# A change to a kernel

A Trainium2 kernel in raw Bass. Each change is traced through the code before it is run; then its result is given, and at the end why.

## The inputs

From the reference program:

~~~python
D_MODEL = 1024
BATCH = 1
SEQ = 512
DEPTH = 1
N_MIXERS = 2
N_META = 16
FOX_HEADS = 16
FOX_HEAD_DIM = D_MODEL // FOX_HEADS
FOX_Q_BLOCK = 128
HGRN_EXPAND = 128
HGRN_HEADS = D_MODEL // HGRN_EXPAND
HGRN_DK = HGRN_EXPAND
HGRN_DV = D_MODEL // HGRN_HEADS
HGRN_CHUNK = 64
FFN_HIDDEN = -(-8 * D_MODEL // (3 * 256)) * 256
N_FOX = (DEPTH + N_MIXERS - 1) // N_MIXERS
N_HGRN = DEPTH // N_MIXERS
EPS = 1e-6
GLA_HEADS = 4
GLA_DK = D_MODEL // 2 // GLA_HEADS
GLA_DV = D_MODEL // GLA_HEADS
GLA_GATE_RANK = 16
GLA_GATE_TAU = 16.0
GLA_CHUNK = 64
GLA_IN = 2 * GLA_HEADS * GLA_DK + GLA_HEADS * GLA_DV + GLA_GATE_RANK + GLA_HEADS * GLA_DV
MLA_HEADS = 8
MLA_NOPE = 128
MLA_ROPE = 64
MLA_V = D_MODEL // MLA_HEADS
MLA_Q_LORA = D_MODEL // 4
MLA_KV_LORA = D_MODEL // 8
MLA_IN = MLA_Q_LORA + MLA_KV_LORA + MLA_ROPE
MLA_SCALE = (MLA_NOPE + MLA_ROPE) ** -0.5
ROPE_THETA = 10000.0
Q_BLOCK = 128
MOE_GROUPS = 8
MOE_PER_GROUP = 8
MOE_EXPERTS = MOE_GROUPS * MOE_PER_GROUP
def setup_inputs(seed=0):
    out = dict(first_inputs(seed))
    for name, value in second_inputs(seed + 1).items():
        if name != "x":
            out[name + "_2"] = value
    return out
def setup_inputs(seed=0):
    import zlib
    import numpy as np
    out = dict(_drawn_inputs(seed))
    spreads = {}
    factors = {'attn_norm': 3.454, 'fox_q_norm': 5.936, 'fox_k_norm': 4.235, 'ffn_norm': 4.125}
    for name, (base, spread) in spreads.items():
        noise = np.random.default_rng([zlib.crc32(name.encode()), seed]).standard_normal(out[name].shape)
        drawn = base * np.exp(spread * noise) if base else spread * noise
        out[name] = __import__('jax').numpy.asarray(drawn.astype(out[name].dtype))
    for name, factor in factors.items():
        out[name] = (out[name] * factor).astype(out[name].dtype)
    return out
~~~

## The kernel

This version passes the check below. Parts that the changes do not touch are left out, as marked.

~~~python
from contextlib import ExitStack
import concourse.bass as bass
from concourse import mybir
F32 = mybir.dt.float32
F32R = mybir.dt.float32r
I32 = mybir.dt.int32
U32 = mybir.dt.uint32
ALU = mybir.AluOpType
ACT = mybir.ActivationFunctionType
AX = mybir.AxisListType.X
P = 128
EPS = 1e-6
NEG = -1e30
W_SLOTS = 2
CK_SLOTS = 4
# ... lines 16 to 21 left out
        self.eng, self.sem, self.n = eng, sem, 0
# ... lines 23 to 27 left out
    def link(self, ins):
        self.inc(ins)
        self.wait()
# ... lines 31 to 33 left out
def program(nc, x, meta_tokens, attn_norm, ffn_norm, final_norm, fox_w_in, fox_b_f, fox_q_norm, fox_k_norm,
            fox_w_out, ffn_w_in, ffn_w_out, attn_norm_2, ffn_norm_2, final_norm_2, gla_w_in, gla_w_gate,
            gla_b_gate, gla_out_norm, gla_w_o, moe_w_group, moe_w_expert, moe_w1, moe_w3, moe_w2, out):
    _, SEQ, D = x.shape
    META = meta_tokens.shape[0]
    T = SEQ // P
    KD = D // P
    HEADS = fox_b_f.shape[1]
    HD = D // HEADS
    HA = HD + 2
    FH = ffn_w_out.shape[1]
    FT = FH // P
    GH = 4
    GK = gla_w_gate.shape[2] // GH
    GV = gla_out_norm.shape[1]
    RANK = gla_w_gate.shape[1]
    QK = GH * GK
    CH = 64
# ... lines 52 to 65 left out
    with ExitStack() as ctx:
        def sb(name, cols, dt=F32):
            return ctx.enter_context(nc.sbuf_tensor(name, [P, cols], dt))
        def sem(name):
            return ctx.enter_context(nc.semaphore(name))
        ps = ctx.enter_context(nc.psum_tensor("ps", [P, 8 * 512], F32))
        def bank(b, n=1):
            return ps[:, b * 512:(b + n) * 512]
        def with_halves(name, cols, at, n):
            plain = sb(name, cols)
            return plain, nc.alloc_sbuf_tensor_at(name + "_halves", [P, n], F32R, offset=nc.sbuf_base - 4 * (cols - at))
        wring, wsplit = with_halves("wring", W_SLOTS * 4096 + CK_SLOTS * 1024, W_SLOTS * 4096, CK_SLOTS * 1024)
        big, bigr = with_halves("big", 16384, 0, 16384)
        xres_t = sb("xres", T * D)
        hT_t, hTr = with_halves("hT", KD * SEQ, 0, KD * SEQ)
        xn_t = sb("xn", T * D)
# ... lines 82 to 93 stand in the diff
        strict = sb("strict", P)
        ones = sb("ones", P)
        amask = sb("amask", P)
        gmask = sb("gmask", P)
        ss = sb("ss", 8)
        rstd = sb("rstd", 8)
        ssq = sb("ssq", 9 * HEADS)
        rsq = sb("rsq", 9 * HEADS)
        zf = sb("zf", 5 * HEADS)
# ... lines 103 to 107 left out
        rinv = sb("rinv", 64)
        decay = sb("decay", GH * NCH)
        ssg = sb("ssg", 3 * GH * T)
        half = sb("half", 2 * GH)
        alrT = xn_t[:, 0:SEQ]
        reset = xn_t[:, SEQ:2 * SEQ]
        xres = xres_t[:, :].rearrange("p (t d) -> p t d", t=T)
# ... lines 115 to 121 stand in the diff
        metan = big[0:META, D:2 * D]
        at = [0]
        def part(n):
            at[0] += n
            return arena[:, at[0] - n:at[0]]
        qa = [part(T * HA).rearrange("p (t d) -> p t d", t=T) for _ in range(2)]
        ka = [part(T * HA).rearrange("p (t d) -> p t d", t=T) for _ in range(2)]
        kam = [part(HA) for _ in range(2)]
        QT = [part(SEQ) for _ in range(2)]
        KT = [part(META + SEQ) for _ in range(2)]
        Pb = [part(META + SEQ) for _ in range(3)]
# ... lines 133 to 138 stand in the diff
        act_h = [bigr[:, f * SEQ:(f + 1) * SEQ] for f in range(FA)]
        act_l = [bigr[:, (FA + f) * SEQ:(FA + f + 1) * SEQ] for f in range(FA)]
        hTl_first = [bigr[:, (k // 2) * 4 * D + 3 * D + (k % 2) * SEQ:(k // 2) * 4 * D + 3 * D + (k % 2 + 1) * SEQ] for k in range(KD)]
        hTl_later = [bigr[:, 12288 + k * SEQ:12288 + (k + 1) * SEQ] for k in range(KD)]
        qT = big[:, 0:2048].rearrange("p (h s) -> p h s", h=GH)
        kT = big[:, 2048:4096].rearrange("p (h s) -> p h s", h=GH)
        gz = big[:, 4096:6144].rearrange("p (h s) -> p h s", h=GH)
# ... lines 146 to 154 left out
        St = arena[:, 4096:6144].rearrange("p (h b v) -> p h b v", h=GH, b=2)
        s_w = [sem(f"weights_in_{i}") for i in range(W_SLOTS)]
        s_hi = sem("chunk_high_half")
        s_lo = sem("chunk_low_half")
        s_ck = sem("chunk_used")
        s_hf = sem("halves_summed")
        s_act = sem("hidden_split")
# ... lines 162 to 168 stand in the diff
        s_pool = sem("pool_self")
        s_ms = sem("mean_square_ready")
        s_pw = sem("root_taken")
        s_dve = sem("dve_self")
        s_act = sem("act_self")
        s_ss = sem("squares_summed")
        s_xn = sem("normed")
        s_tp = sem("transposed")
        s_tpA = sem("transposed_out_act")
        s_tpD = sem("transposed_out_dve")
        s_mB = sem("proj_done")
        s_eA = sem("proj_out_act")
        s_eD = sem("proj_out_dve")
        s_mg = sem("gate_proj_done")
# ... lines 183 to 186 left out
        s_rs = sem("head_rstd")
        s_hr = sem("head_roots")
# ... lines 189 to 257 left out
        W0 = fox_w_in[0].rearrange("(k p) n -> p k n", p=P)
        WO = fox_w_out[0].rearrange("(k p) n -> p k n", p=P)
        WI = ffn_w_in[0].rearrange("(k p) n -> p k n", p=P)
        W2 = ffn_w_out[0].rearrange("(k p) n -> p k n", p=P)
        WG = gla_w_in[0].rearrange("(k p) n -> p k n", p=P)
        WGO = gla_w_o[0].rearrange("(k p) n -> p k n", p=P)
        tiles, tile_at, tile_ready, tile_release = [], {}, {}, {}
        slot_count = [0] * W_SLOTS
# ... lines 266 to 277 stand in the diff
                    chunks.append((name, c) if cols == 512 else (name, None))
                    if ends is None or c < k - 1 and cols == 512:
                        n_ck[0] += 1
# ... lines 281 to 306 stand in the diff
        wo_end = len(chunks)
        n_ck[0] -= CK_SLOTS - 1
        n_out = 8
        halves = [(0, FA), (FA, FT)]
        out_tiles = {}
        for f0, f1 in halves:
            for j in range(f0 // 2, f1 // 2):
                add_tile(f"in{j}", 512, [(0, KD, 0, WI[:, :, j * 256:(j + 1) * 256]),
                                         (0, KD, 256, WI[:, :, FH + j * 256:FH + (j + 1) * 256])], ends=(s_mH, 2 * (j + 1)))
            for j in range(2):
                n_out += 4
                out_tiles[f0, j] = []
                for a in range(f0, f1, 8):
                    n = min(8, f1 - a)
                    add_tile(f"out{j}_{a}", 512, [(0, n, 0, W2[:, a:a + n, j * 512:(j + 1) * 512])],
                             ends=(s_mO, n_out) if a + n == f1 else None)
# ... lines 323 to 326 left out
        for name, c0, n in (("a", 2 * QK + D, 1), ("q", 0, 1), ("k", QK, 1), ("v", 2 * QK, 2), ("r", 2 * QK + D + RANK, 2)):
            for j in range(n):
# ... lines 329 to 333 left out
                cols = RANK if name == "a" else 512
                parts = [(0, KD, 0, WG[:, :, c0 + j * 512:c0 + j * 512 + cols])]
# ... lines 336 to 342 left out
        for j in range(2):
            add_tile(f"gwo{j}", 512, [(0, KD, 0, WGO[:, :, j * 512:(j + 1) * 512])],
                     ends=(s_mO, n_out + 4 * (j + 1)))
# ... lines 346 to 352 left out
        def chunk_views(c):
            name, k = chunks[c]
            src = tile_at[name] if k is None else tile_at[name][:, k, :]
            o = (c % CK_SLOTS) * 1024
            if k is None:
                n = src.shape[1] * src.shape[2]
                return (src,) + tuple(wsplit[:, o + i * 512:o + i * 512 + n].rearrange("p (k n) -> p k n", k=src.shape[1]) for i in range(2))
            return src, wsplit[:, o:o + 512], wsplit[:, o + 512:o + 1024]
        for end in (wo_end, ffn_end, len(chunks)):
            last_together(end)
# ... lines 363 to 369 stand in the diff
            if c == attn_end:
                act.wait_ge(s_mg, 2 * T)
            if c == gla_end:
                act.wait_ge(s_mr, 2 * T)
            act.copy(hi, src).then_inc(s_hi, 1)
        def low_half(pool, c):
            src, hi, lo = chunk_views(c)
            pool.wait_ge(s_hi, c + 1)
            pool.tensor_tensor(lo, src, hi, ALU.subtract).then_inc(s_lo, 1)
        F_ACT = [2 * KD - 1, 2 * KD + 5, 3 * KD + 1, 3 * KD + 5]
        F_POOL = [2 * KD + 4, 3 * KD, 3 * KD + 4]
# ... lines 381 to 385 left out
        def evacs(units, u):
            return sum(v[3] == units[u][3] for v in units[:u + 1])
# ... lines 388 to 446 left out
        sidx = sb("sidx", E_SLOTS, I32)
        @block.sync
        def _(sp):
            for t in range(T):
                sp.dma_start(xres[:, t, :], x[0, t * P:(t + 1) * P, :]).then_inc(s_x[t], 16)
            for w, (slot, dmas, release) in enumerate(tiles):
# ... lines 453 to 459 stand in the diff
                    sp.wait_ge(s_gu, last)
                for g, src in enumerate((W1, W3)):
                    sp.dma_start(w13[:, g, :, :].rearrange("p k n -> p (k n)"), src[e]).then_inc(s_e13[j], 16)
            def down_in(e, j, last=None):
                _, w2 = eslot(j)
                if last is not None:
                    sp.wait_ge(s_my, last)
                sp.dma_start(w2.rearrange("p k n -> p (k n)"), WW2[e]).then_inc(s_e2[j], 16)
# ... lines 468 to 470 left out
            sp.wait_ge(s_go, GH * T)
            sp.dma_start(rtw[:, :, 0:GROUPS], moe_w_group[0].rearrange("(k p) n -> p k n", p=P)).then_inc(s_rtw, 16)
            sp.dma_start(rtw[:, :, GROUPS:NR], moe_w_expert[0].rearrange("(k p) n -> p k n", p=P)).then_inc(s_rtw, 16)
# ... lines 474 to 476 left out
            sp.wait_ge(*tile_release["gwo0"])
            gate_up_in(2, 2)
            sp.wait_ge(*tile_release["gwo1"])
            gate_up_in(3, 3)
            sp.wait_ge(s_mO, out_done)
            gate_up_in(4, 4)
            gate_up_in(5, 5)
            sp.wait_ge(s_rt, 1)
            for e in range(2, 5):
                down_in(e, e)
            sp.wait_ge(s_hnd, 16 * T)
            sp.wait_ge(s_tab, 1)
# ... lines 489 to 494 left out
            sp.wait_ge(s_tabs, 2)
            n_over = sp.value_load(ovf_i[0:1, SPILL:SPILL + 1], min_val=0, max_val=SPILL)
            with sp.If(n_over > 0):
                with sp.Fori(0, n_over) as i:
                    sp.wait_ge(s_my, i + EXPERTS)
# ... lines 500 to 502 left out
            sp.wait_ge(s_fin, 1)
            for t in range(T):
                sp.wait_ge(s_fin, t + 1)
                sp.dma_start(out[0, t * P:(t + 1) * P, :], xres[:, t, :]).then_inc(s_out, 16)
            sp.wait_ge(s_out, 16 * T)
# ... lines 508 to 529 stand in the diff
                squared[0] += 1
                wait(act, s_ss, n - 1)
# ... lines 532 to 553 stand in the diff
                act.activation(scr[n % 2][0:rows, :], src, ACT.Square).then_inc(s_sqh, 1)
            def proj_out(tile):
                for u, (name, j, t, eng) in enumerate(unitsB):
                    if eng == "A" and (name, j) == tile:
# ... lines 558 to 590 stand in the diff
                act.wait_ge(s_qkt, 3 * h + i + 1)
                if h >= 2 and i == 0:
                    act.wait_ge(s_S, T * (h - 1))
                dst, gain, n = ((QT[h % 2][0:HA, :], qgain, SEQ), (KT[h % 2][0:HA, META:META + SEQ], kgain, SEQ),
                                (KT[h % 2][0:HA, 0:META], kgain, META))[i]
                act.activation(dst, bank(QB)[0:HA, 0:n], ACT.Copy, scale=gain[0:HA, :]).then_inc(s_qkA, 1)
# ... lines 597 to 604 left out
            def pt_out(s):
# ... lines 606 to 610 left out
                act.copy(PT[s % 2][:, P:P * (i + 2)], ps[:, PTB + P:PTB + P * (i + 2)]).then_inc(s_ptA, 1)
            act.wait_ge(s_rs, 9)
# ... lines 613 to 622 left out
            for t in range(T):
                act.wait_ge(s_eg, T + t + 1)
                act.activation(qkvg[:, t, 3 * D:], qkvg[:, t, 3 * D:], ACT.Sigmoid).then_inc(s_sig, 1)
# ... lines 626 to 652 left out
            def gla_proj_out(kind):
                for u, (name, j, t, eng) in enumerate(unitsG):
                    if name == kind:
                        act.wait_ge(s_mG, u + 1)
                        if name == "q":
                            act.activation(qT[:, t, :], bank(u % 8), ACT.Copy, scale=float(GK) ** -0.5).then_inc(s_gA, 1)
                        else:
                            act.activation(gz[:, t, :], bank(u % 8), ACT.Identity, bias=bgate[:, t:t + 1]).then_inc(s_gA, 1)
            def factors(h):
                act.wait_ge(s_gdv, 3 * h + 1)
                act.activation(tmp1, tmp1, ACT.Exp).then_inc(s_gac, 1)
                act.wait_ge(s_gac, 7 * h + 1)
                act.activation(tmp1, tmp1, ACT.Ln, bias=1.0).then_inc(s_gac, 1)
# ... lines 666 to 668 left out
                act.activation(Ex[0], D1, ACT.Exp, scale=1 / TAU).then_inc(s_gac, 1)
                act.activation(Ex[1], D1, ACT.Exp, scale=-1 / TAU).then_inc(s_gac, 1)
                act.activation(Ex[2], gg[:, h, :], ACT.Exp, scale=1 / TAU).then_inc(s_gac, 1)
                act.activation(Ex[3], D2, ACT.Exp, scale=1 / TAU).then_inc(s_gac, 1)
                act.activation(decay[:, h * NCH:(h + 1) * NCH].rearrange("p (c a) -> p c a", a=1),
                               gg[:, h, :].rearrange("p (c s) -> p c s", c=NCH)[:, :, CH - 1:CH],
                               ACT.Exp, scale=1 / TAU).then_inc(s_gac, 1)
# ... lines 676 to 683 left out
            for h in range(GH):
                act.wait_ge(s_gU, 2 * h + 1)
                act.copy(kst[:, h, :, :], bank(h).rearrange("p (t d) -> p t d", t=T)).then_inc(s_kst, 1)
# ... lines 687 to 707 left out
            act.activation(xw[:, T:2 * T], xw[:, T:2 * T], ACT.Exp).then_inc(s_rte, 1)
            def xT_out(b, j):
                act.wait_ge(s_mx1, b + 1)
                wait(act, s_gu, b - 1)
                act.copy(xeT[j % 2].rearrange("p k c -> p (k c)"), bank(j % 2)[:, 0:KD * C]).then_inc(s_mxA, 1)
# ... lines 713 to 717 left out
            def y_out(b, j):
# ... lines 719 to 721 left out
                act.copy(ye[j % 2][:, 0:512], bank(6 + j % 2)[0:C, :]).then_inc(s_myA, 1)
# ... lines 723 to 739 left out
            with act.If(n_over > 0):
                with act.Fori(0, n_over) as i:
                    act.wait_ge(s_mx1, i + (EXPERTS + 1))
                    act.copy(xeT[0].rearrange("p k c -> p (k c)"), bank(0)[:, 0:KD * C]).then_inc(s_mxA, 1)
# ... lines 744 to 748 left out
                    act.copy(ye[0][:, 0:512], bank(6)[0:C, :]).then_inc(s_myA, 1)
# ... lines 750 to 753 left out
        def _(pe):
            def transposes(n, ready, added=0):
                if added:
                    pe.wait_ge(s_res, added)
                for t in range(T):
                    pe.wait_ge(*ready(t))
                    for k in range(KD):
                        last = pe.transpose(bank(k)[:, t * P:(t + 1) * P], xn[:, t, k * P:(k + 1) * P], ident[:, :])
# ... lines 762 to 768 stand in the diff
                return pe.matmul(out, lhs[0], rhs[0], start=False, stop=stop)
            def chunk(name, k):
                c = chunk_at[name] + (k or 0)
                pe.wait_ge(s_lo, c + 1)
                return chunk_views(c)[1:]
# ... lines 774 to 813 stand in the diff
                for t in range(T):
                    o = b[:, t * H:(t + 1) * H]
                    pe.matmul(o, ones[0:META, :], zf[0:META, T * H:(T + 1) * H], start=True, stop=False)
                    for j in range(t):
                        pe.matmul(o, ones[:, :], zf[:, j * H:(j + 1) * H], start=False, stop=False)
# ... lines 819 to 840 stand in the diff
            banks_free(unitsB, s_eA, s_eD)
            NS = HEADS * T
            def qk(h, i):
                if i == 0:
                    pe.wait_ge(s_stage, h + 1)
# ... lines 846 to 883 left out
            def gate_step(s):
# ... lines 885 to 894 left out
                if k == KD - 1:
                    last.then_inc(s_mg, 1)
# ... lines 897 to 932 left out
            def out_projection(n, name):
                for j in range(2):
                    output_sums(j, [(f"{name}{j}", k, (hTh[k], hTl_later[k]), (lambda k=k: halves_ready(n, k)) if j == 0 else lambda: None)
                                    for k in range(KD)],
                                lambda: pe.wait_ge(s_tpD, KD * (n + 1) + 1) if j else None, together=j == 1)
# ... lines 938 to 995 left out
            for c in range(NCH):
                t, r = divmod(c, 2)
                rows = slice(r * CH, (r + 1) * CH)
                for h in range(GH):
# ... lines 1000 to 1005 left out
                    if r == 0:
                        if t >= 2:
                            pe.wait_ge(s_go, (t - 2) * GH + (h | 1) + 1)
                        last = pe.matmul(o, atm[:, h, t, :], gv[:, t, h * GV:(h + 1) * GV], start=(h % 2 == 0), stop=False,
                                         skip_group_check=True)
# ... lines 1011 to 1062 left out
            def A(b, j, n):
# ... lines 1064 to 1139 left out
        def _(dve):
# ... lines 1141 to 1145 left out
            def tp_out(n, gain):
                for k in range(KD):
                    dve.wait_ge(s_tpA, KD * n + k + 1)
                    lo = (hTl_later if n else hTl_first)[k]
                    if gain is not None:
                        dve.scalar_tensor_tensor(out=lo, in0=bank(k), scalar=gain[:, k:k + 1], in1=hTh[k], op0=ALU.mult,
                                                 op1=ALU.subtract).then_inc(s_tpD, 1)
                    else:
                        dve.tensor_tensor(lo, bank(k), hTh[k], ALU.subtract).then_inc(s_tpD, 1)
            def whole_hT(lows, which=range(KD)):
                for k in which:
                    dve.tensor_tensor(hT[:, k, :], hTh[k], lows[k], ALU.add).then_inc(s_hf, 1)
            def normed_tile(t, n_ss):
# ... lines 1159 to 1189 stand in the diff
                    dve.wait_ge(s_eD, evacs(unitsB, u))
                    dve.scalar_tensor_tensor(out=zt[:, :], in0=zf[:, :], scalar=-1.0, in1=zf[:, :], op0=ALU.mult, op1=ALU.min).then_inc(s_lf, 1)
                    dve.wait_ge(s_lf, 3)
                    dve.scalar_tensor_tensor(out=zf[:, :], in0=zf[:, :], scalar=0.0, in1=zt[:, :], op0=ALU.min, op1=ALU.subtract).then_inc(s_lf, 1)
                elif name == "c":
                    n = T * H
                    me.link(dve.memset(cc[:, :], 0.0))
                    dve.tensor_copy(cc[:, 0:n], b[:, 0:n])
# ... lines 1198 to 1203 stand in the diff
                        dve.tensor_reduce(ssq[0:rows, n * H:(n + 1) * H], scr[n % 2][0:rows, :].rearrange("p (h d) -> p h d", h=H),
                                          AX, ALU.add).then_inc(s_rs, 1)
                    dve.wait_ge(s_rs, 9)
                    dve.tensor_scalar(ssq[:, :], ssq[:, :], 1.0 / HD, EPS, ALU.mult, ALU.add).then_inc(s_rs, 1)
                    dve.wait_ge(s_hr, 2)
                    me.link(dve.tensor_tensor(newton, rsq[:, :], rsq[:, :], ALU.mult))
# ... lines 1210 to 1221 stand in the diff
                i = s % T
                n = META + P * (i + 1)
                dve.wait_ge(s_S, s + 1)
                me.link(dve.tensor_tensor(sbank(s, n - P, n), sbank(s, n - P, n), amask[:, :], ALU.add))
                me.link(dve.tensor_reduce(mxn[:, s:s + 1], sbank(s, 0, n), AX, ALU.max))
                dve.tensor_scalar(mxn[:, 64 + s:65 + s], mxn[:, s:s + 1], -1.0, None, ALU.mult).then_inc(s_mx, 1)
            def attn_out(s):
# ... lines 1229 to 1231 left out
                dve.tensor_scalar(xn[:, i, h * HD:(h + 1) * HD], bank(OB)[:, 0:HD], rinv[:, s:s + 1], None, ALU.mult).then_inc(s_o, 1)
            def gate_out(g):
                j, t = divmod(g, T)
                dve.wait_ge(s_mg, g + 1)
                dve.tensor_copy(qkvg[:, t, 3 * D + j * 512:3 * D + (j + 1) * 512], bank(GB)).then_inc(s_eg, 1)
# ... lines 1237 to 1250 left out
            for t in range(T):
                dve.wait_ge(s_sig, t + 1)
                dve.tensor_tensor(xn[:, t, :], xn[:, t, :], qkvg[:, t, 3 * D:], ALU.mult).then_inc(s_og, 1)
# ... lines 1254 to 1264 left out
            def norm_tile(n_ss, n_res):
                def norm(t):
                    dve.wait_ge(s_res, n_res + T + t + 1)
                    dve.wait_ge(s_ss, n_ss + t + 1)
                    rms_scale(rstd[:, t:t + 1], ss[:, t:t + 1], D)
                    dve.tensor_scalar(xn[:, t, :], xres[:, t, :], rstd[:, t:t + 1], None, ALU.mult).then_inc(s_xn, 1)
# ... lines 1271 to 1273 left out
            def hidden_values(f0, f1):
                for f in range(f0, f1):
# ... lines 1276 to 1280 left out
                    dve.tensor_tensor(act_l[f - f0], prod[f % 2], act_h[f - f0], ALU.subtract).then_inc(s_act, 1)
            def second_input(t):
                dve.wait_ge(s_row, 16)
                dve.wait_ge(s_res, 16 + T + t + 1)
                dve.wait_ge(s_ss, 10 + NORMS.index((0, t)))
# ... lines 1286 to 1296 left out
            def gla_proj_out(kind, jj):
                for u, (name, j, t, eng) in enumerate(unitsG):
# ... lines 1299 to 1302 left out
                    if name == "a":
                        dve.tensor_copy(alrT[0:RANK, :], b[0:RANK, :]).then_inc(s_gD, 1)
# ... lines 1305 to 1521 left out
            def mean_square(t):
                dve.wait_ge(s_ss, 21 + t + 1)
# ... lines 1524 to 1537 left out
        def _(pool):
# ... lines 1539 to 1561 left out
            pool.memset(ss[:, 7:8], 0.0).then_inc(s_cst, 1)
            rooted = Count(pool, s_pw)
            def root(v):
                pool.wait_ge(s_ms, rooted.n + 1)
                rooted.inc(pool.tensor_tensor(v, v, half[0:v.shape[0], 0:v.shape[1]], ALU.pow))
# ... lines 1567 to 1574 stand in the diff
            low_halves(0, attn_end)
            H = HEADS
            pool.wait_ge(s_rs, 9)
            for b in range(2):
                me.inc(pool.memset(qa[b][:, :, HD:HD + 1], 1.0))
                me.inc(pool.memset(ka[b][:, :, HD + 1:HA], 1.0))
                me.inc(pool.memset(kam[b][0:META, HD + 1:HA], 1.0))
            me.wait()
            pool.wait_ge(s_hr, 3)
# ... lines 1584 to 1588 left out
            for h in range(H):
# ... lines 1590 to 1600 left out
                pool.tensor_copy(kam[b][0:META, HD:HD + 1], ncc[0:META, T * H + h:T * H + h + 1]).then_inc(s_stage, 1)
# ... lines 1602 to 1608 left out
            pool.dma_start(gainrow[:, :], ffn_norm_2.to_broadcast([P, D])).then_inc(s_row2, 16)
            pool.wait_ge(s_tp, KD * 4 + 1)
# ... lines 1611 to 1613 left out
            ends = [ffn_end + c for c in F_POOL] + [gla_end]
            for h in range(GH):
                low_halves(ends[h - 1] if h else ffn_end + CK_SLOTS, ends[h])
                if h == 0:
                    pool.wait_ge(s_gD, evacs(unitsG, kl))
# ... lines 1619 to 1623 left out
            for t in range(T):
                pool.wait_ge(s_er, 2 * t + 2)
                v = gr[:, t, :].rearrange("p (h n) -> p h n", h=GH)
                pool.tensor_tensor(v, v, outn[:, :].unsqueeze(1).to_broadcast([P, GH, GV]), ALU.mult).then_inc(s_gr, 1)
# ... lines 1628 to 1633 left out
            pool.dma_start(gainrow[:, :], final_norm_2.rearrange("(a n) -> a n", a=1).to_broadcast([P, D])).then_inc(s_row2, 16)
            pool.wait_ge(s_tp, KD * 5 + 1)
            small = dict(base=0, allow_small_or_imprecise_dtypes=True)
# ... lines 1637 to 1726 left out
def kernel(**inputs):
# ... lines 1728 to 1733 left out
    for name in _INS:
        a = _np.ascontiguousarray(inputs[name])
        arrays[f"in_{name}_dram"] = a
        args.append(nc.dram_tensor(f"in_{name}_dram", a.shape, _mybir.dt.from_np(a.dtype), kind="ExternalInput").ap())
    args.append(nc.dram_tensor("out_0_dram", inputs["x"].shape, _mybir.dt.float32, kind="ExternalOutput").ap())
# ... lines 1739 to 1741 left out
~~~

## The check

Each version is built for the chip and then run in the instruction-level simulator with its race detector on. The run must end, and the outputs must be finite and agree with the reference within bounds. A version can fail by a data race, a semaphore race, a deadlock, NaN or inf, wrong values, a read of memory that it has not written, or a refusal by the build. The simulator fills memory that was never written with NaN and refuses most reads of bytes that still belong to an earlier tile.

## Change 1, to the kernel above

~~~diff
--- before.py
+++ after.py
@@ -82,12 +82,12 @@
         mkv = sb("mkv", 2 * D)
         arena, hTm2 = with_halves("arena", 6144, 3328, 2 * KD * META)
         gainrow = sb("gainrow", D)
-        gcols = sb("gcols", 3 * KD)
+        NGAIN = 3 * KD + GH + 2
+        gcol = sb("gcol", NGAIN)
+        gcols, bgate = gcol[:, 0:3 * KD], gcol[:, 3 * KD:3 * KD + GH]
+        qgain, kgain = gcol[:, NGAIN - 2:NGAIN - 1], gcol[:, NGAIN - 1:NGAIN]
         outn = sb("outn", GV)
-        qgain = sb("qgain", 1)
-        kgain = sb("kgain", 1)
         bf = sb("bf", HEADS)
-        bgate = sb("bgate", GH)
         wgate = sb("wgate", QK)
         ident = sb("ident", P)
         tri = sb("tri", P)
@@ -115,7 +115,7 @@
         hT = wring[:, W_SLOTS * 4096:].rearrange("p (k s) -> p k s", k=KD)
         hTh = [hTr[:, k * SEQ:(k + 1) * SEQ] for k in range(KD)]
         xn = xn_t[:, :].rearrange("p (t d) -> p t d", t=T)
-        hTm = big[:, 2 * D:2 * D + KD * META].rearrange("p (k s) -> p k s", k=KD)
+        hTm = arena[:, 3584:3584 + KD * META].rearrange("p (k s) -> p k s", k=KD)
         hTm_h, hTm_l = (hTm2[:, i * KD * META:(i + 1) * KD * META].rearrange("p (k s) -> p k s", k=KD) for i in range(2))
         qkvg = big[:, :].rearrange("p (t n) -> p t n", t=T)
         metax = big[0:META, 0:D]
@@ -133,6 +133,8 @@
         PT = [part(5 * P) for _ in range(2)]
         scr = [arena[:, 4096:5120], arena[:, 5120:6144]]
         newton = arena[:, 4096:4096 + 9 * HEADS]
+        gain_rows = arena[0:NGAIN, 0:P]
+        fT = arena[0:HEADS, 1536:1536 + SEQ]
         sg = [arena[:, 0:512], arena[:, 512:1024]]
         prod = [arena[:, 1024:1536], arena[:, 1536:2048]]
         FA = FT // 4 * 2 + 2
@@ -162,7 +164,10 @@
         s_x = [sem(f"x_in_{t}") for t in range(T)]
         s_meta = sem("meta_in")
         s_small = sem("small_in")
-        s_gain = sem("first_gain_in")
+        s_gz = sem("gain_rows_zeroed")
+        s_gin = sem("gain_rows_in")
+        s_gT = sem("gain_rows_transposed")
+        s_gain = sem("gain_columns_ready")
         s_row = sem("gainrow_in")
         s_row2 = sem("later_gainrow_in")
         s_cst = sem("constants_made")
@@ -266,12 +271,12 @@
         chunks, chunk_at = [], {}
         released = []
         n_ck = [0]
-        def add_tile(name, cols, parts, release=None, ends=None):
+        def add_tile(name, cols, parts, release=None, ends=None, hold=None):
             w = len(tiles)
             slot = w % W_SLOTS
             k = max(a + n for a, n, _, _ in parts)
             view = wring[:, slot * 4096:slot * 4096 + k * cols].rearrange("p (k n) -> p k n", k=k)
-            slot_count[slot] += 16 * len(parts)
+            slot_count[slot] += 16 * (len(parts) if w else 2)
             if release is None:
                 chunk_at[name] = len(chunks)
                 for c in range(k if cols == 512 else 1):
@@ -281,26 +286,28 @@
                         released.append((s_ck, n_ck[0]))
                     else:
                         released.append(ends)
-                release = (s_lo, len(chunks))
+                release = hold or (s_lo, len(chunks))
             tiles.append((slot, [(view[:, a:a + n, c:c + s.shape[2]], s) for a, n, c, s in parts], release))
             tile_at[name], tile_ready[name], tile_release[name] = view, (s_w[slot], slot_count[slot]), release
         unitsB = []
-        for name, c0, n in (("k", D, 2), ("q", 0, 2), ("f", 4 * D, 1), ("v", 2 * D, 2), ("g", 3 * D, 2)):
-            for j in range(n):
-                if name == "f":
-                    unitsB.append((name, j, 0, "D"))
-                elif name == "v" and j == 1:
-                    unitsB.append(("c", 0, 0, "D"))
-                if name != "f":
-                    for t in range(T + (name in "kv")):
-                        if name != "g":
-                            unitsB.append((name, j, t, "AD"[t % 2]))
-                cols = HEADS if name == "f" else 512
-                parts = [(0, KD, 0, W0[:, :, c0 + j * 512:c0 + j * 512 + cols])]
-                if name == "g":
-                    add_tile(f"{name}{j}", cols, parts, release=(s_mg, T * (j + 1)))
-                else:
-                    add_tile(f"{name}{j}", cols, parts, ends=(s_mB, len(unitsB)))
+        for name, j in (("k", 0), ("f", 0), ("k", 1), ("q", 0), ("q", 1), ("v", 0), ("v", 1), ("g", 0), ("g", 1)):
+            c0 = {"q": 0, "k": D, "v": 2 * D, "g": 3 * D, "f": 4 * D}[name] + j * 512
+            cols = HEADS if name == "f" else 512
+            parts = [(0, KD, 0, W0[:, :, c0:c0 + cols])]
+            if name == "f":
+                unitsB += [("f", 0, 0, "D"), ("ft", 0, 0, "D")]
+                add_tile("f0", cols, parts, ends=(s_mB, len(unitsB) - 1))
+            elif name == "g":
+                add_tile(f"{name}{j}", cols, parts, release=(s_mg, T * (j + 1)))
+            else:
+                unitsB += [(name, j, t, "AD"[t % 2]) for t in range(T)]
+                ends = (s_mB, len(unitsB))
+                if name in "kv":
+                    unitsB.append((name, j, T, "A"))
+                add_tile(f"{name}{j}", cols, parts, ends=ends, hold=(s_mB, len(unitsB)) if name in "kv" else None)
+            if (name, j) == ("k", 1):
+                unitsB.append(("c", 0, 0, "D"))
+        first_of = {v[:2]: u for u, v in reversed(list(enumerate(unitsB)))}
         attn_end = len(chunks)
         for j in range(2):
             add_tile(f"wo{j}", 512, [(0, KD, 0, WO[:, :, j * 512:(j + 1) * 512])], ends=(s_mO, 4 * (j + 1)))
@@ -363,7 +370,9 @@
         def high_half(act, c):
             name, k = chunks[c]
             src, hi, _ = chunk_views(c)
-            if c == chunk_at[name]:
+            if c == 0:
+                act.wait_ge(s_w[0], 16)
+            elif c == 4 or c == chunk_at[name] and name != "k0":
                 act.wait_ge(*tile_ready[name])
             if c >= CK_SLOTS:
                 act.wait_ge(*released[c - CK_SLOTS])
@@ -453,7 +462,16 @@
                 if w >= W_SLOTS:
                     sp.wait_ge(*tiles[w - W_SLOTS][2])
                 for dst, src in dmas:
-                    sp.dma_start(dst, src).then_inc(s_w[slot], 16)
+                    if w == 0:
+                        for k in range(0, KD, 4):
+                            sp.dma_start(dst[:, k:k + 4, :], src[:, k:k + 4, :]).then_inc(s_w[slot], 16)
+                    else:
+                        sp.dma_start(dst, src).then_inc(s_w[slot], 16)
+                if w == W_SLOTS - 1:
+                    sp.dma_start(bf[:, :], fox_b_f.to_broadcast([P, HEADS])).then_inc(s_small, 16)
+                    sp.dma_start(outn[:, :], gla_out_norm.to_broadcast([P, GV])).then_inc(s_small, 16)
+                    sp.dma_start(wgate[0:RANK, :], gla_w_gate[0]).then_inc(s_small, 16)
+                    sp.dma_start(gainrow[:, :], final_norm.rearrange("(a n) -> a n", a=1).to_broadcast([P, D])).then_inc(s_row, 16)
             def gate_up_in(e, j, last=None):
                 w13, _ = eslot(j)
                 if last is not None:
@@ -508,22 +526,16 @@
         @block.scalar
         def _(act):
             me = Count(act, s_act)
-            small = [
-                (gcols[:, KD:2 * KD], ffn_norm[0].rearrange("(k p) -> p k", p=P)),
-                (gcols[:, 2 * KD:3 * KD], attn_norm_2[0].rearrange("(k p) -> p k", p=P)),
-                (qgain[0:HD, :], fox_q_norm.rearrange("a p -> p a")),
-                (kgain[0:HD, :], fox_k_norm.rearrange("a p -> p a")),
-                (bgate[:, :], gla_b_gate[0].rearrange("(k p) -> p k", p=P)),
-                (bf[:, :], fox_b_f.to_broadcast([P, HEADS])),
-                (outn[:, :], gla_out_norm.to_broadcast([P, GV])),
-                (wgate[0:RANK, :], gla_w_gate[0]),
-            ]
             act.dma_start(metax, meta_tokens).then_inc(s_meta, 16)
-            with nc.allow_non_contiguous_dma("small gains, once"):
-                act.dma_start(gcols[:, 0:KD], attn_norm[0].rearrange("(k p) -> p k", p=P)).then_inc(s_gain, 16)
-                for dst, src in small:
-                    act.dma_start(dst, src).then_inc(s_small, 16)
-            act.dma_start(gainrow[:, :], final_norm.rearrange("(a n) -> a n", a=1).to_broadcast([P, D])).then_inc(s_row, 16)
+            act.wait_ge(s_gz, 1)
+            rows = 0
+            for v, n in ((attn_norm, KD), (ffn_norm, KD), (attn_norm_2, KD), (gla_b_gate, GH)):
+                act.dma_start(gain_rows[rows:rows + n, :], v[0].rearrange("(k p) -> k p", p=P)).then_inc(s_gin, 16)
+                rows += n
+            act.dma_start(gain_rows[rows:rows + 1, 0:HD], fox_q_norm).then_inc(s_gin, 16)
+            act.dma_start(gain_rows[rows + 1:rows + 2, 0:HD], fox_k_norm).then_inc(s_gin, 16)
+            act.wait_ge(s_gz, 2)
+            act.activation(scr[1][0:1, 0:1], zf[0:1, 0:1], ACT.Square)
             squared = [0]
             def squares(n, t, src, rows=P):
                 n = squared[0]
@@ -532,22 +544,23 @@
                 act.activation(scr[n % 2][0:rows, :], src, ACT.Square, accum_out=ss[0:rows, t:t + 1]).then_inc(s_ss, 1)
             def tp_out(n, gain):
                 for k in range(KD) if n < 5 else range(0, KD, 2):
-                    act.wait_ge(s_tp, KD * n + (n > 0) + k + 1)
+                    if n == 0 and k in (4, 6):
+                        high_half(act, k // 2)
+                    act.wait_ge(s_tp, KD * n + 1 + k + 1)
                     act.activation(hTh[k] if n < 5 else hT[:, k, :], bank(k), ACT.Copy,
                                    scale=gain[:, k:k + 1] if gain is not None else 1.0).then_inc(s_tpA, 1)
             def high_halves(first, end, before):
                 for c in range(first, end):
                     before(c)
                     high_half(act, c)
+            act.wait_ge(s_meta, 16)
+            squares(0, T, metax, META)
             for t in range(T):
                 act.wait_ge(s_x[t], 16)
                 squares(0, t, xres[:, t, :])
-            act.wait_ge(s_meta, 16)
-            squares(0, T, metax, META)
-            high_halves(0, CK_SLOTS, lambda c: None)
-            act.wait_ge(s_gain, 16)
+            high_halves(0, 2, lambda c: None)
+            act.wait_ge(s_gain, 2)
             tp_out(0, gcols[:, 0:KD])
-            act.wait_ge(s_small, 16 * len(small))
             def headsq(n, src, rows=P):
                 if n >= 2:
                     act.wait_ge(s_rs, n - 1)
@@ -558,33 +571,36 @@
                         act.wait_ge(s_mB, u + 1)
                         o = {"q": 0, "k": D, "v": 2 * D}[name] + j * 512
                         if t == T:
-                            act.copy(mkv[0:META, o - D:o - D + 512], bank(u % 8)[0:META, :]).then_inc(s_eA, 1)
+                            for g in range(4):
+                                last = act.copy(mkv[0:META, o - D + g * P:o - D + (g + 1) * P], bank(u % 8)[32 * g:32 * g + META, 0:P])
+                            last.then_inc(s_eA, 1)
                         else:
                             act.copy(qkvg[:, t, o:o + 512], bank(u % 8)).then_inc(s_eA, 1)
-            q_end = chunk_at["f0"] - 1
+            v_at = chunk_at["v0"]
             def before_chunk(c):
                 for tile in (("k", 0), ("k", 1), ("q", 0), ("q", 1), ("v", 0)):
                     if chunk_at[f"{tile[0]}{tile[1]}"] + KD - 1 + CK_SLOTS == c:
                         proj_out(tile)
-                n = c - (q_end + CK_SLOTS + 1)
-                if n == 1:
+                if c == chunk_at["k1"] + KD - 1:
                     act.wait_ge(s_lf, 1)
                     act.activation(zt[:, :], zt[:, :], ACT.Exp).then_inc(s_lf, 1)
                     act.wait_ge(s_lf, 2)
                     act.activation(zt[:, :], zt[:, :], ACT.Ln, bias=1.0).then_inc(s_lf, 1)
+                n = c - (v_at + CK_SLOTS)
                 if n == 0:
-                    act.wait_ge(s_eA, sum(v[3] == "A" and v[0] in "qk" for v in unitsB))
-                    act.wait_ge(s_eD, sum(v[3] == "D" and v[0] in "qk" for v in unitsB))
-                n = c - (q_end + CK_SLOTS + 4)
+                    act.wait_ge(s_eA, evacs(unitsB, first_of["q", 1] + 2))
+                    act.wait_ge(s_eD, evacs(unitsB, first_of["q", 1] + 3))
                 if 0 <= n < 2 * T:
                     headsq(n, qkvg[:, n % T, n // T * D:(n // T + 1) * D])
                 elif n == 2 * T:
                     headsq(n, mkv[0:META, 0:D], META)
+                if c == attn_end - 1:
+                    act.wait_ge(s_rs, 10)
+                    act.activation(rsq[:, :], ssq[:, :], ACT.Ln).then_inc(s_hr, 1)
+                    act.wait_ge(s_hr, 1)
+                    act.activation(rsq[:, :], rsq[:, :], ACT.Exp, scale=-0.5).then_inc(s_hr, 1)
             high_halves(CK_SLOTS, attn_end, before_chunk)
-            act.wait_ge(s_rs, 10)
-            act.activation(rsq[:, :], ssq[:, :], ACT.Ln).then_inc(s_hr, 1)
-            act.wait_ge(s_hr, 1)
-            act.activation(rsq[:, :], rsq[:, :], ACT.Exp, scale=-0.5).then_inc(s_hr, 1)
+            act.wait_ge(s_small, 16 * 3)
             proj_out(("v", 1))
             NS = HEADS * T
             def qk_out(h, i):
@@ -762,7 +778,7 @@
                         if t == T - 1:
                             last.then_inc(s_tp, 1)
             def halves_ready(n, k):
-                pe.wait_ge(s_tpD, KD * n + (n > 0) + min(KD, k + 4) if n else KD + 1)
+                pe.wait_ge(s_tpD, KD * n + 1 + min(KD, k + 4 if n else k + 1))
             def three(out, lhs, rhs, start, stop):
                 pe.matmul(out, lhs[1], rhs[0], start=start, stop=False)
                 pe.matmul(out, lhs[0], rhs[1], start=False, stop=False)
@@ -774,40 +790,67 @@
             def cut(halves, a, b):
                 return tuple(v[:, a:b] for v in halves)
             pe.wait_ge(s_cst, 1)
-            transposes(0, lambda t: (s_xn, t + 1))
-            pe.wait_ge(s_xn, T + 1)
+            pe.wait_ge(s_gin, 16 * 6)
+            pe.transpose(bank(6)[:, 0:NGAIN], gain_rows, ident[0:NGAIN, 0:NGAIN]).then_inc(s_gT, 1)
+            pe.wait_ge(s_xn, 1)
+            for k in range(KD):
+                last = pe.transpose(bank(7)[:, k * META:(k + 1) * META], metan[:, k * P:(k + 1) * P], ident[0:META, 0:META])
+            last.then_inc(s_tp, 1)
             pe.wait_ge(s_tpD, 1)
-            for k in range(KD):
-                last = pe.transpose(bank(0)[:, k * META:(k + 1) * META], metan[:, k * P:(k + 1) * P], ident[0:META, 0:META])
-            last.then_inc(s_tp, 1)
+            transposes(0, lambda t: (s_xn, t + 2))
             def free(units, u, sA, sD):
                 if u >= 8:
                     v = u - 8
                     pe.wait_ge(sA if units[v][3] == "A" else sD, evacs(units, v))
             def project(units, first, name, j, n, hTl, moving, sA, sD, done):
-                mine = [u for u, v in enumerate(units) if v[:2] == (name, j)]
+                mine = [u for u, v in enumerate(units) if v[:2] == (name, j) and v[2] < T]
                 tile = ("g" if n else "") + f"{name}{j}"
                 for k in range(KD):
                     w = chunk(tile, k)
-                    if first:
-                        halves_ready(n, k)
                     for u in mine:
                         t = units[u][2]
+                        if first and (k == 0 or t == 0):
+                            halves_ready(0, max(k, t))
                         if k == 0:
                             free(units, u, sA, sD)
-                        x = ((hTh[k][:, t * P:(t + 1) * P], hTl[k][:, t * P:(t + 1) * P]) if t < T else
-                             (hTm_h[:, k, :], hTm_l[:, k, :]))
                         if moving:
-                            last = three(bank(u % 8)[0:P if t < T else META, :], x, w, k == 0, k == KD - 1)
+                            last = three(bank(u % 8), (hTh[k][:, t * P:(t + 1) * P], hTl[k][:, t * P:(t + 1) * P]), w, k == 0, k == KD - 1)
                         else:
                             last = three(bank(u % 8), cut(w, t * P, (t + 1) * P), (hTh[k], hTl[k]), k == 0, k == KD - 1)
                         if k == KD - 1:
                             last.then_inc(done, 1)
                     if k < KD - 1:
                         last.then_inc(s_ck, 1)
+                    if (tile, k) == ("k1", 1):
+                        forget_by_token()
+            def meta_rows(name, j):
+                u = first_of[name, j] + T
+                free(unitsB, u, s_eA, s_eD)
+                for k in range(KD):
+                    for g in range(4):
+                        last = pe.matmul(bank(u % 8)[32 * g:32 * g + META, 0:P], hTm[:, k, :], tile_at[f"{name}{j}"][:, k, g * P:(g + 1) * P],
+                                         start=(k == 0), stop=(k == KD - 1), skip_group_check=True)
+                last.then_inc(s_mB, 1)
+            def forget_by_head():
+                u = first_of["f", 0]
+                w = chunk("f0", None)
+                free(unitsB, u, s_eA, s_eD)
+                free(unitsB, u + 1, s_eA, s_eD)
+                for k in range(KD):
+                    three(bank((u + 1) % 8)[0:META, T * HEADS:(T + 1) * HEADS], (hTm_h[:, k, :], hTm_l[:, k, :]),
+                          tuple(v[:, k, :] for v in w), k == 0, k == KD - 1)
+                for k in range(KD):
+                    last = three(bank(u % 8)[0:HEADS, :], tuple(v[:, k, :] for v in w), (hTh[k], hTl_first[k]), k == 0, k == KD - 1)
+                last.then_inc(s_mB, 1)
+            def forget_by_token():
+                u = first_of["ft", 0]
+                pe.wait_ge(s_eD, evacs(unitsB, u - 1))
+                for t in range(T):
+                    last = pe.transpose(bank(u % 8)[:, t * HEADS:(t + 1) * HEADS], fT[:, t * P:(t + 1) * P], ident[0:HEADS, 0:HEADS])
+                last.then_inc(s_mB, 1)
             def cumulated():
                 pe.wait_ge(s_lf, 4)
-                u = [v[0] for v in unitsB].index("c")
+                u = first_of["c", 0]
                 free(unitsB, u, s_eA, s_eD)
                 b = bank(u % 8)
                 H = HEADS
@@ -819,22 +862,15 @@
                     pe.matmul(o, tri[:, :], zf[:, t * H:(t + 1) * H], start=False, stop=True)
                 pe.matmul(b[0:META, T * H:(T + 1) * H], tri[0:META, 0:META], zf[0:META, T * H:(T + 1) * H],
                           start=True, stop=True).then_inc(s_mB, 1)
-            for name, j in (("k", 0), ("k", 1), ("q", 0), ("q", 1), ("f", 0), ("v", 0), ("c", 0), ("v", 1)):
+            for name, j in (("k", 0), ("f", 0), ("k", 1), ("c", 0), ("q", 0), ("q", 1), ("v", 0), ("v", 1)):
                 if name == "c":
                     cumulated()
-                    continue
-                if name != "f":
+                elif name == "f":
+                    forget_by_head()
+                else:
                     project(unitsB, (name, j) == ("k", 0), name, j, 0, hTl_first, True, s_eA, s_eD, s_mB)
-                    continue
-                u = [v[0] for v in unitsB].index("f")
-                w = chunk("f0", None)
-                free(unitsB, u, s_eA, s_eD)
-                for t in range(T + 1):
-                    for k in range(KD):
-                        x = (hTh[k][:, t * P:(t + 1) * P], hTl_first[k][:, t * P:(t + 1) * P]) if t < T else (hTm_h[:, k, :], hTm_l[:, k, :])
-                        last = three(bank(u % 8)[0:P if t < T else META, t * HEADS:(t + 1) * HEADS], x,
-                                     tuple(v[:, k, :] for v in w), k == 0, k == KD - 1)
-                last.then_inc(s_mB, 1)
+                    if name in "kv":
+                        meta_rows(name, j)
             def banks_free(units, sA, sD):
                 pe.wait_ge(sA, sum(v[3] == "A" for v in units))
                 pe.wait_ge(sD, sum(v[3] == "D" for v in units))
@@ -1159,31 +1195,34 @@
                 dve.wait_ge(s_ss, n_ss)
                 rms_scale(rstd[:, t:t + 1], ss[:, t:t + 1], D)
                 dve.tensor_scalar(xn[:, t, :], xres[:, t, :], rstd[:, t:t + 1], None, ALU.mult).then_inc(s_xn, 1)
-            for t in range(T):
-                normed_tile(t, t + 1)
-            dve.wait_ge(s_ss, T + 1)
+            dve.memset(gain_rows, 1.0).then_inc(s_gz, 1)
+            dve.memset(zf[:, :], 0.0).then_inc(s_gz, 1)
+            me.link(dve.memset(ssq[:, :], 1.0))
+            dve.wait_ge(s_ss, 1)
             rms_scale(rstd[0:META, T:T + 1], ss[0:META, T:T + 1], D)
             dve.tensor_scalar(metan, metax, rstd[0:META, T:T + 1], None, ALU.mult).then_inc(s_xn, 1)
-            dve.wait_ge(s_gain, 16)
-            tp_out(0, gcols[:, 0:KD])
-            dve.wait_ge(s_tp, KD + 1)
-            me.link(dve.tensor_tensor(hTm, bank(0)[:, 0:KD * META].rearrange("p (k s) -> p k s", k=KD),
+            dve.wait_ge(s_gT, 1)
+            dve.tensor_copy(gcol[:, :], bank(6)[:, 0:NGAIN]).then_inc(s_gain, 1)
+            dve.wait_ge(s_gain, 1)
+            dve.tensor_scalar(qgain[0:HD, :], qgain[0:HD, :], float(HD) ** -0.5, None, ALU.mult).then_inc(s_gain, 1)
+            dve.wait_ge(s_tp, 1)
+            me.link(dve.tensor_tensor(hTm, bank(7)[:, 0:KD * META].rearrange("p (k s) -> p k s", k=KD),
                                       gcols[:, 0:KD].unsqueeze(2).to_broadcast([P, KD, META]), ALU.mult))
             me.link(dve.tensor_copy(hTm_h, hTm))
             dve.tensor_tensor(hTm_l, hTm, hTm_h, ALU.subtract).then_inc(s_tpD, 1)
+            for t in range(T):
+                normed_tile(t, t + 2)
+            tp_out(0, gcols[:, 0:KD])
             H = HEADS
-            me.link(dve.memset(zf[:, :], 0.0))
-            me.link(dve.memset(ssq[:, :], 1.0))
-            dve.wait_ge(s_small, 16 * 8)
-            me.link(dve.memset(qgain[HD:P, :], 1.0))
-            me.link(dve.memset(kgain[HD:P, :], 1.0))
-            me.link(dve.tensor_scalar(qgain[0:HD, :], qgain[0:HD, :], float(HD) ** -0.5, None, ALU.mult))
             for u, (name, j, t, eng) in enumerate(unitsB):
                 if eng != "D":
                     continue
                 dve.wait_ge(s_mB, u + 1)
                 b = bank(u % 8)
                 if name == "f":
+                    dve.tensor_copy(fT, b[0:H, :]).then_inc(s_eD, 1)
+                elif name == "ft":
+                    dve.wait_ge(s_small, 16 * 3)
                     dve.tensor_tensor(zf[0:META, T * H:], b[0:META, T * H:(T + 1) * H], bf[0:META, :], ALU.add)
                     dve.tensor_tensor(zf[:, 0:T * H].rearrange("p (t h) -> p t h", t=T), b[:, 0:T * H].rearrange("p (t h) -> p t h", t=T),
                                       bf[:, :].unsqueeze(1).to_broadcast([P, T, H]), ALU.add).then_inc(s_eD, 1)
@@ -1198,6 +1237,10 @@
                     dve.tensor_copy(cc[0:META, n:], b[0:META, n:n + H]).then_inc(s_eD, 1)
                     dve.wait_ge(s_eD, evacs(unitsB, u))
                     dve.tensor_scalar(ncc[:, :], cc[:, :], -1.0, None, ALU.mult).then_inc(s_c, 1)
+                else:
+                    o = {"q": 0, "k": D, "v": 2 * D}[name] + j * 512
+                    dve.tensor_copy(qkvg[:, t, o:o + 512], b).then_inc(s_eD, 1)
+                if (name, j, t) == ("q", 1, T - 1):
                     for n in range(9):
                         rows = P if n < 8 else META
                         dve.wait_ge(s_sqh, n + 1)
@@ -1210,12 +1253,6 @@
                     me.link(dve.tensor_tensor(newton, newton, ssq[:, :], ALU.mult))
                     me.link(dve.tensor_scalar(newton, newton, -0.5, 1.5, ALU.mult, ALU.add))
                     dve.tensor_tensor(rsq[:, :], rsq[:, :], newton, ALU.mult).then_inc(s_hr, 1)
-                else:
-                    o = {"q": 0, "k": D, "v": 2 * D}[name] + j * 512
-                    if t == T:
-                        dve.tensor_copy(mkv[0:META, o - D:o - D + 512], b[0:META, :]).then_inc(s_eD, 1)
-                    else:
-                        dve.tensor_copy(qkvg[:, t, o:o + 512], b).then_inc(s_eD, 1)
             NS = HEADS * T
             dve.wait_ge(s_cst, 1)
             def rowmax(s):
@@ -1567,8 +1604,8 @@
             def row_roots():
                 for t in range(T):
                     root(rstd[:, t:t + 1])
+            root(rstd[0:META, T:T + 1])
             row_roots()
-            root(rstd[0:META, T:T + 1])
             def low_halves(first, end):
                 for c in range(first, end):
                     low_half(pool, c)
~~~

### Trace

1. Hunks in order.
   - Buffers: `gcol` (30 columns) replaces `gcols`, `bgate`, `qgain` and `kgain`. `hTm` moves to `arena[:, 3584:3712]`. `gain_rows` and `fT` are new arena views.
   - Semaphores: `s_gz`, `s_gin`, `s_gT` are added, and `s_gain` is reused.
   - Tiles: `hold` is added. Tile 0 counts 32 on `s_w[0]`. The order becomes k0, f0, k1, q0, q1, v0, v1, g0, g1.
   - `high_half`: chunk 0 waits 16, chunk 4 waits for the full tile.
   - SP: k0 arrives in two DMAs. `bf`, `outn`, `wgate` and `gainrow` move to SP.
   - ACT: six row DMAs, a dummy Square, the meta rows first, and moved norm work.
   - PE: gain transpose in bank 6, meta transpose in bank 7, `meta_rows`, `forget_by_head`, `forget_by_token`.
   - DVE: reordered setup, an `ft` unit, and the norm block after q1. Pool: the meta root goes first.

2. Arena space. `hTm2` covers 3328 to 3584 and `hTm` covers 3584 to 3712, while `scr` starts at 4096. `Pb[0]` covers 3268 to 3796 and is filled only after the score matmuls, which PE issues after the last `meta_rows`. `fT` at 1536 to 2048 lies under `QT`, which is written much later. These are separate in time.

3. Gain rows. DVE sets `gain_rows` to 1.0 (30 rows), and ACT waits `s_gz` 1 before its DMAs. The rows are 8+8+8+4+1+1 = 30. PE waits `s_gin` 96, the whole sum of six DMAs, so no partial count is used. `gcol` is copied from bank 6 and `s_gain` reaches 1, then 2 after the q scaling. ACT waits 2. The partitions 64 to 127 of the head gains hold 1.0 from the memset, as the removed memsets gave.

4. Banks at the start. DVE reads banks 6 and 7 before `s_tpD` 1, and PE waits for that before `transposes(0, ...)`. Meta makes `s_tp` 1, and ACT waits `KD*0 + 1 + k + 1`, which is 2 for k=0. Low half k gives `s_tpD` k+2, and `halves_ready(0, k)` asks k+2. For k=0 and t=0..3 it asks 2..5, so bank t is emptied before unit t writes it.

5. Units: k0 is 0-3, its meta 4, f 5, ft 6, k1 7-10, meta 11, c 12, q0 13-16, q1 17-20, v0 21-24, meta 25, v1 26-29, meta 30. PE increments `s_mB` in that order, because `forget_by_token` runs at k1, k=1, before unit 7 ends. The k0 chunk release is `s_mB` 4 and its hold is 5, so the tile stays until `meta_rows` has read it. For f, `ends` is 6, matching its increment. v1's hold is 31. All of these agree.

6. Is there a cycle around k1? PE at k1, k=0 needs `s_eA` 1 for unit 8. ACT gives it in `before_chunk(11)`. It first needs chunks 9 and 10, which are released by k0 chunks 5 and 6. PE at ft needs `s_eD` 3, which is the `fT` copy. ACT at chunk 16 needs `s_lf` 1, which DVE gives after ft, already transposed at chunk 10. No circle forms.

7. Is there a cycle around the norm? headsq runs at chunks 37 to 45. DVE, after unit 20, waits for `s_sqh` 9 and then `s_hr` 2, which ACT gives at chunk 48. Chunk 47 needs v1 k=2 (`released[43]`). v1's units 26-29 need units 18-21 evacuated. Unit 20 is copied before the DVE block, and unit 21 goes out at chunk 44. Unit 30 needs unit 22 from DVE, after the norm block, and chunk 48 does not depend on unit 30. It progresses.

8. `meta_rows` writes bank partitions 32g to 32g+15 for g=0..3. Per the Trainium skill's PSUM page, `first_mm` clears bits per bank and quadrant, so the four interleaved groups do not clear one another. Output starts 0, 32, 64 and 96 are legal column tiles. ACT copies each back to partitions 0-15 and increments after the last copy.

9. `zf` memset now increments `s_gz` without a DVE self-wait. ACT waits 2, and its later `s_tpA` increments order DVE behind it before ft writes `zf`. Closed.

10. The dummy `act.activation(scr[1][0:1, 0:1], ...)` has no increment, and `squares` number 1 writes `scr[1]` with nothing but queue order between. The existing `wait(act, s_ss, n - 1)` and `me.link(dve.memset(cc...))` guard like overlaps. Does the detector demand a wait for write after write on one engine? The printed lines do not settle it. It stays an open second risk.

11. The split k0 load. SP issues `for k in range(0, KD, 4): ... .then_inc(s_w[slot], 16)`: DMA 1 brings k 0-3, DMA 2 brings k 4-7, both on `s_w[0]`, with no wait between. ACT at chunk 0 does `act.wait_ge(s_w[0], 16)` and reads `dst[:, 0, :]`, with chunks 1-3 following under no further wait on `s_w[0]`. The final count is 32. Could another line separate the increments? `s_x` is another semaphore, and `w == 0` has no release wait. None does.

12. Each DMA adds its 16 in single steps from up to 16 engines. The Trainium skill's DMA page says completion is not FIFO per issuing engine. It adds that a wait for a partial total over two in-flight DMAs on one semaphore can pass before the first has landed, which calls for one semaphore per in-flight slot. So the value 16 can be made by increments of either DMA. Every other printed multi-DMA wait here (among them `s_gin` 96, `s_small` 48, k0 chunk 4 at 32) asks for the full sum, and `s_x` has one semaphore per tile.

13. The missed ordering is also a read of `wring` against DMA 1's writes, but the cause sits in the semaphore and holds on every schedule as an ambiguous wait.

14. Weighing: counts, banks and progress close. The ambiguous `s_w[0]` wait is the firm fault, and the dummy Square's overlap is only possible. The forecast is a semaphore race at the first high half. The remaining doubt is whether the detector treats two DMAs of one queue as ordered.

Verdict before the run: it fails with a semaphore race (chance of passing: 27 in 100).

### Result

The version failed with a data race.

~~~text
RaceCondition: Single-core race (core 0)
WRITE(arena) without proper synchronization with prior op WRITE(arena) which is Activation instruction #8, but this WRITE is only synchronized with Activation instructions through #0.
Prior Instruction I-347 : ACT Activation wait:S[gain_rows_zeroed]>=2 out=[dt.float32@arena_set+5120:[[6144, 1], [1, 1]]] in=[dt.float32@zf_set:[[80, 1], [1, 1]], 0, 1, 0] func=ActivationFunctionType.Square 
Current Instruction I-351 : ACT Activation wait:S[x_in_0]>=16 out=[dt.float32@arena_set+5120:[[6144, 128], [1, 1024]], dt.float32@ss_set:[[8, 128], [1, 1]]] in=[dt.float32@xres_set:[[4096, 128], [1, 1024]], 0, 1, 0] func=ActivationFunctionType.Square  update:S[squares_summed]++1
~~~

## Trying a fix

Step 10 found it: I-347, the dummy Square, writes `scr[1]` (arena+5120) without increment; I-351, square number 1, rewrites it. The dummy needs an increment awaited before `squares`. Steps 11 and 12 name the kindred unproven order on `s_w[0]`; k0's first half gets its own semaphore.

~~~diff
--- before.py
+++ after.py
@@ -169,4 +169,5 @@
         s_gT = sem("gain_rows_transposed")
         s_gain = sem("gain_columns_ready")
+        s_k0 = sem("first_tile_half_in")
         s_row = sem("gainrow_in")
         s_row2 = sem("later_gainrow_in")
@@ -277,5 +278,5 @@
             k = max(a + n for a, n, _, _ in parts)
             view = wring[:, slot * 4096:slot * 4096 + k * cols].rearrange("p (k n) -> p k n", k=k)
-            slot_count[slot] += 16 * (len(parts) if w else 2)
+            slot_count[slot] += 16 * len(parts)
             if release is None:
                 chunk_at[name] = len(chunks)
@@ -372,5 +373,5 @@
             src, hi, _ = chunk_views(c)
             if c == 0:
-                act.wait_ge(s_w[0], 16)
+                act.wait_ge(s_k0, 16)
             elif c == 4 or c == chunk_at[name] and name != "k0":
                 act.wait_ge(*tile_ready[name])
@@ -465,5 +466,5 @@
                     if w == 0:
                         for k in range(0, KD, 4):
-                            sp.dma_start(dst[:, k:k + 4, :], src[:, k:k + 4, :]).then_inc(s_w[slot], 16)
+                            sp.dma_start(dst[:, k:k + 4, :], src[:, k:k + 4, :]).then_inc(s_w[slot] if k else s_k0, 16)
                     else:
                         sp.dma_start(dst, src).then_inc(s_w[slot], 16)
@@ -536,5 +537,6 @@
             act.dma_start(gain_rows[rows + 1:rows + 2, 0:HD], fox_k_norm).then_inc(s_gin, 16)
             act.wait_ge(s_gz, 2)
-            act.activation(scr[1][0:1, 0:1], zf[0:1, 0:1], ACT.Square)
+            act.activation(scr[1][0:1, 0:1], zf[0:1, 0:1], ACT.Square).then_inc(s_gz, 1)
+            act.wait_ge(s_gz, 3)
             squared = [0]
             def squares(n, t, src, rows=P):
~~~

`s_gz` reaches 2 from DVE and 3 from the dummy, whose increment follows the wait for 2; the wait for 3 then orders every later square. Chunk 0 waits for `s_k0` 16 and chunk 4 for `s_w[0]` 16, each a full count of one DMA, and later slot totals shrink alike. One more semaphore is taken. The larger risk is a fault in the reordered units that the early stop hid. Chance of passing: 66 in 100.

The patched version passed the check.

The pass confirms that the wait for `s_gz` 3 removes the reported race; the patched version was not run on a chip. The split onto `s_k0` also passed, but no run tested it alone, so the fault of steps 11 and 12 is not shown by a message. "later slot totals shrink alike" holds for slot 0 only. ACT gives up overlapping the dummy Square with the first real one.

## Why change 1 failed

The rule that decides the case is the detector's, and the message shows it: two writes of the same bytes on ACT need a wait or an explicit drain that covers the first one. `squares` carries such a wait for its own earlier squares, but the call for t=0 takes n=1, so `wait(act, s_ss, n - 1)` asks for 0. Before the change `scr[1]` had no earlier writer there.

For this pair only the checker objects: both writes are discarded outputs, since `squares` keeps only `accum_out`, and `scr[1]` is first read after `headsq` has rewritten it.

The trace in hindsight. Step 10 stopped one inference short. It found nothing but queue order before `squares` number 1, yet ended "The printed lines do not settle it". It noted that `wait(act, s_ss, n - 1)` and `me.link(dve.memset(cc[:, :], 0.0))` cover like overlaps, but did not conclude that the detector wants a wait or an explicit drain between two writes of one scratch on ACT.

Step 14 ranked `s_w[0]` first, although ACT reaches the second `squares` call before `high_halves(0, 2, ...)`. Its forecast of a semaphore race at the first high half was wrong in kind and in place: the run stopped earlier, with a data race on `arena`.

Steps 11 and 12 name a second fault that the DMA page supports: two DMAs in flight on one semaphore can make 16 before the first has landed, so stale weights are possible on a chip. The second DMA's increments are ordered neither after the wait nor after the first DMA's increments. No run showed this fault by itself. The patched version does not have it: `s_k0` takes the first half, `s_w[0]` the second, and tile 0's count on its slot returns to 16. Steps 4 and 5, on which the order of the first banks and units rests, hold on recount.

To carry over. When a change adds an instruction that writes shared scratch, find the next accesses to those bytes, on ACT, DVE and Pool those on the same engine too, and see that a wait or an explicit drain before each of them covers the new write; a guard that evaluates to 0 orders nothing. Rank faults by their place in the engine's stream.
